# A change to a kernel

A Trainium2 kernel in raw Bass. Each change is traced through the code before it is run; then its result is given, and at the end why.

## The inputs

From the reference program:

~~~python
D_MODEL = 1024
BATCH = 1
SEQ = 256
DEPTH = 2
GRID_W = 64
CTX_LEN = 256
N_MIXERS = 3
Q_BLOCK = 128
ROPE_THETA = 10000.0
NORM_EPS = 1e-6
N_MOD = 6
MLA_HEADS = 8
MLA_Q_LORA = 512
MLA_KV_LORA = 256
MLA_NOPE = 128
MLA_ROPE = 64
MLA_V = 128
CONV_WIDTH = 3
CONV_DIM = D_MODEL
GQA_HEADS = 16
GQA_KV_HEADS = 8
GQA_HEAD_DIM = 128
MOE_GROUPS = 4
MOE_EXPERTS_PER_GROUP = 8
MOE_EXPERTS = MOE_GROUPS * MOE_EXPERTS_PER_GROUP
MOE_TOP_K = 2
MOE_FF = 512
MOE_BLOCK = 128
N_A_LAYERS = DEPTH // 2
N_B_LAYERS = DEPTH - N_A_LAYERS
RMS_EPS = 1e-6
GATED_NORM_EPS = 1e-5
SSM_EXPAND = 2
SSM_D_INNER = SSM_EXPAND * D_MODEL
SSM_HEAD_DIM = 64
SSM_N_HEADS = SSM_D_INNER // SSM_HEAD_DIM
SSM_N_GROUPS = 8
SSM_D_STATE = 128
SSM_CONV = 4
SSM_CHUNK = 128
SSM_CONV_DIM = SSM_D_INNER + 2 * SSM_N_GROUPS * SSM_D_STATE
SSM_IN_DIM = SSM_D_INNER + SSM_CONV_DIM + SSM_N_HEADS
ATT_PATTERNS = ((128, 1), (512, 4), (2048, 16))
ATT_N_GROUPS = len(ATT_PATTERNS)
ATT_HEAD_DIM = 128
def setup_inputs(seed=0):
    out = dict(first_inputs(seed))
    for name, value in second_inputs(seed + 1).items():
        if name != "x":
            out[name + "_2"] = value
    return out
def setup_inputs(seed=0):
    import zlib
    import numpy as np
    out = dict(_drawn_inputs(seed))
    spreads = {}
    factors = {'mla_g_q': 8.0,
     'mla_g_kv': 5.9,
     'a_norm_2': 3.796,
     'ssm_conv_b_2': 4.102,
     'ssm_d_2': 53.328,
     'ssm_norm_2': 5.718,
     'kv_norm_2': 8.0,
     'b_norm_2': 8.0,
     'ffn_norm_2': 5.367}
    for name, (base, spread) in spreads.items():
        noise = np.random.default_rng([zlib.crc32(name.encode()), seed]).standard_normal(out[name].shape)
        drawn = base * np.exp(spread * noise) if base else spread * noise
        out[name] = __import__('jax').numpy.asarray(drawn.astype(out[name].dtype))
    for name, factor in factors.items():
        out[name] = (out[name] * factor).astype(out[name].dtype)
    return out
~~~

## The kernel

This version passes the check below. Parts that the changes do not touch are left out, as marked.

~~~python
import itertools
from contextlib import ExitStack
import numpy as np
import concourse.bass as bass
from concourse import mybir
from concourse.alu_op_type import AluOpType as ALU
F32 = mybir.dt.float32
F32R = mybir.dt.float32r
I32 = mybir.dt.int32
U32 = mybir.dt.uint32
ACT = mybir.ActivationFunctionType
AX = mybir.AxisListType
P = 128
# ... lines 14 to 18 left out
KD = D // P
# ... lines 20 to 23 left out
MLA_HEADS = 8
# ... lines 25 to 31 left out
GROUPS = 4
PER_GROUP = 8
ROUTES = 1 + GROUPS
EXPERTS = GROUPS * PER_GROUP
FF = 512
KF = FF // P
# ... lines 38 to 49 left out
ATT_HEADS = 8
# ... lines 51 to 67 left out
    at, out = 0, {}
# ... lines 69 to 75 left out
    at, out = 0, {}
# ... lines 77 to 80 left out
MATS = ["ident", "ones_1024", "ones_512", "ones_256", "ones", "before", "upto"]
# ... lines 82 to 86 left out
    def up(self, *key):
        self.n += self.step
        if key:
            self.mark(*key)
        return self.sem, self.step
    def mark(self, *key):
        assert self.known or key not in self.values, key
        assert not self.known or self.values[key] == self.n, key
        self.values[key] = self.n
    def at(self, *key):
        return self.sem, self.values[key] if self.known else 1
# ... lines 98 to 103 left out
        self.engine, self.passed = engine, {}
    def wait_ge(self, sem, value):
        if value > self.passed.get(sem, 0):
            self.passed[sem] = value
            self.engine.wait_ge(sem, value)
# ... lines 109 to 117 left out
class Arena:
    def __init__(self, tensor, size, rounded):
        self.tensor, self.size, self.at, self.rounded = tensor, size, 0, rounded
    def take_twins(self, *shape):
        at = self.at
        plain = self.take(*shape)
        self.at = at
        return plain, self.take(*shape, tensor=self.rounded)
    def take_rounded(self, *shape):
        return self.take(*shape, tensor=self.rounded)
    def take(self, *shape, tensor=None):
        n = int(np.prod(shape))
        view = shaped((tensor or self.tensor)[:, self.at:self.at + n], shape)
        self.at += n
        assert self.at <= self.size, (self.at, self.size)
        return view
# ... lines 134 to 145 left out
        self.psum, self.first, self.table = psum, first, {}
        self.restart()
    def restart(self):
        self.turn, self.held, self.emptied = 0, set(), [self.first] * len(self.psum)
# ... lines 150 to 153 left out
        (before, name), self.emptied[b], self.table[key] = self.emptied[b], (signal, key), b
# ... lines 155 to 159 left out
    def of(self, *key):
        return self.psum[self.table[key]]
# ... lines 162 to 164 left out
        self.slots, self.rounded = zip(*[k.twins(f"ring_{i}", [P, SLOT]) for i in range(RING)])
# ... lines 166 to 183 left out
class Chunk:
# ... lines 185 to 211 left out
    def round_scalar(self, e, w):
# ... lines 213 to 215 left out
        e.activation(ring.rounded[(self.number + 1) % RING][:, 0:n].bitcast(F32R), ring.slots[self.number % RING][:, 0:n],
                     ACT.Copy).then_inc(*self.k.act.up("high", self.name))
# ... lines 218 to 223 left out
    def round_piece_scalar(self, e, w, q):
# ... lines 225 to 227 left out
        e.activation(ring.rounded[(self.number + 1) % RING][:, cols].bitcast(F32R), ring.slots[self.number % RING][:, cols],
                     ACT.Copy).then_inc(*self.k.act.up("high", self.name, q))
# ... lines 230 to 244 left out
        self.first = name[-1] * n_k
# ... lines 246 to 257 left out
class Modulation:
    def __init__(self, k, layer, first, steps, row):
        self.k, self.layer, self.first, self.end, self.row = k, layer, first, first + steps, row
# ... lines 261 to 265 left out
    def step_tensor(self, e, w, at, turn=True):
        k, chunk = self.k, self.chunks[at]
        bank, emptied = k.banks.next(k.act, "mod row", self.layer, at)
# ... lines 269 to 280 left out
        bank, emptied = k.banks.next(k.dve, "mod part", self.layer, at)
# ... lines 282 to 288 left out
    def step_scalar(self, e, w, at):
# ... lines 290 to 293 left out
        bank = k.banks.of("mod row", self.layer, at)
        e.activation(self.row(at), bank[:, :], ACT.Copy).then_inc(*k.act.up("mod row", self.layer, at))
# ... lines 296 to 314 left out
class Squares:
# ... lines 316 to 320 left out
    def square_scalar(self, e, w, n, value, ready):
        k = self.k
        w.wait_ge(*ready)
        if n >= len(self.buffers):
            w.wait_ge(*k.pe.at("sum", self.name, n - len(self.buffers)))
        self.square(e, n, value).then_inc(*k.act.up("square", self.name, n))
    def open_tensor(self, e, w):
        k = self.k
        _, emptied = k.banks.next(k.act, "root", self.name)
        k.banks.hold("root", self.name)
        w.wait_ge(*emptied)
    def sum(self, e, n, final):
        buf = self.buffers[n % len(self.buffers)]
        return e.matmul(self.k.banks.of("root", self.name)[:, 0:self.T], self.k.mat(f"ones_{D}"), buf, start=n == 0, stop=final)
    def tile_tensor(self, e, w, n, final):
        k = self.k
        w.wait_ge(*k.act.at("square", self.name, n))
        self.sum(e, n, final).then_inc(*k.pe.up("sum", self.name, n))
# ... lines 339 to 343 left out
class PooledSquares(Squares):
# ... lines 345 to 348 left out
    def square_scalar(self, e, w, n, value, ready):
        k = self.k
        if n == 0:
            e.activation(k.root_of_one[:, self.number:self.number + 1], k.mat("ones")[:, 0:1], ACT.Sqrt).then_inc(*k.act.up())
# ... lines 353 to 364 left out
    def tile_tensor(self, e, w, n, final):
        k = self.k
        if final:
            bank = k.banks.of("root", self.name)[:, 0:self.T]
            w.wait_ge(*k.pool.at("added", self.name, n - 1))
            e.matmul(bank, k.mat(f"ones_{D}"), self.total, start=True, stop=False)
            w.wait_ge(*k.act.at("square", self.name, n))
            e.matmul(bank, k.mat(f"ones_{D}"), self.buffers[n % 2], start=False, stop=True
                     ).then_inc(*k.pe.up("sums", self.name))
            k.banks.drop("root", self.name)
class Kernel:
    def __init__(self, nc, ctx, a):
# ... lines 377 to 380 left out
        self.constants = self.counted("constants_landed", 16)
        self.psum = [ctx.enter_context(nc.psum_tensor(f"bank_{i}", [P, BANK], F32)) for i in range(8)]
        self.banks = Banks(self.psum, (self.constants, ("constants",)))
        self.ring = Ring(self)
# ... lines 385 to 391 stand in the diff
        self.mod = self.sb("mod", [P, 2, N_MOD * KD, 2])
        self.gain = self.sb("gain", [P, 2, 2, KD, 2])
        self.silu_cond = self.sb("silu_cond", [P, KD, 32])
        self.root_of_one, self.n_pooled = self.sb("root_of_one", [P, 8]), 0
        self.twice = self.sb("twice", [P, 2, KD])
        self.arena_size = 17488
        self.arena_tensor, self.arena_rounded = self.twins("arena", [P, self.arena_size])
    def counted(self, name, step=1):
        self.signals.append(Signal(self.ctx.enter_context(self.nc.semaphore(name)), step))
        return self.signals[-1]
    def sb(self, name, shape, dt=F32):
        return self.ctx.enter_context(self.nc.sbuf_tensor(name, shape, dt))
    def twins(self, name, shape):
        at = -(-self.nc.sbuf_base // 32) * 32
        plain = self.sb(name, shape)
        return plain, self.nc.alloc_sbuf_tensor_at(name + "_rounded", shape, F32, offset=at)
# ... lines 408 to 410 left out
        at, shape = self.layout[name]
        return shaped(self.cols[:, at:at + int(np.prod(shape))], shape)
    def row(self, name):
# ... lines 414 to 420 stand in the diff
        w.wait_ge(*self.dve.at("end", name))
        w.wait_ge(*self.pool.at("end", name))
# ... lines 423 to 427 left out
    def product(self, e, out, lhs, rhs, n_k):
        for k in range(n_k):
# ... lines 430 to 436 stand in the diff
            w.wait_ge(*ready[a])
            for k in range(n_k):
# ... lines 439 to 443 left out
            ends.append(end)
        return ends
    def linear3_tensor(self, e, w, chunk, tag, first, n, values, n_k, T, empties, tiles=None, after=None):
# ... lines 447 to 479 left out
    def first_tiles_tensor(self, e, w, chunk, tag, n, values, n_k, T, empties, tiles, pieces=False):
        outs, (high,), (low,) = [], chunk.high(), chunk.low()
        for t in range(n):
            bank, emptied = self.banks.next(empties(t), tag, t)
            w.wait_ge(*emptied)
            outs.append((bank[:, 0:T], (tag, t), slice(t * P, (t + 1) * P)))
# ... lines 486 to 488 left out
        bank, emptied = self.banks.next(self.act, "root", name)
# ... lines 490 to 518 left out
    def norm_parts_scalar(self, e, w, tag, value, high, chunk=None):
        for k in range(KD):
            w.wait_ge(*self.dve.at(tag, "value", k))
            e.activation(high(k).bitcast(F32R), value(k), ACT.Copy).then_inc(*self.act.up(tag, "high", k))
# ... lines 523 to 526 left out
    def modulated_parts_vector(self, e, w, tag, layer, T, high, low, chunk=None):
# ... lines 528 to 534 left out
        for k in range(KD):
            for c, cols in halves:
                e.scalar_tensor_tensor(self.A[:, k, cols], self.X[:, k, cols], self.gain[:, layer, 0, k, c:c + 1],
# ... lines 538 to 552 left out
    def gated_vector(self, e, w, tag, m, T, layer, j):
        out = self.banks.of(tag, m)
        w.wait_ge(*self.pe.at(tag, m))
        for c in range(T // SEQ):
            cols = slice(c * SEQ, (c + 1) * SEQ)
            end = e.scalar_tensor_tensor(self.X[:, m, cols], out[:, cols], self.mod[:, layer, j * KD + m, c:c + 1],
                                         self.X[:, m, cols], ALU.mult, ALU.add)
            end.then_inc(*self.dve.up())
        self.dve.mark(tag, m)
    def plain_vector(self, e, w, tag, m):
        w.wait_ge(*self.pe.at(tag, m))
        e.tensor_tensor(self.X[:, m, 0:SEQ], self.banks.of(tag, m)[:, 0:SEQ], self.X[:, m, 0:SEQ], ALU.add
                        ).then_inc(*self.dve.up(tag, m))
class Start:
    def __init__(self, k):
        self.k = k
    def sync(self, e, w):
        k, a = self.k, self.k.a
        e.dma_start(k.X[:, :, 0:SEQ], a["xT"].rearrange("(k p) t -> p k t", p=P)).then_inc(*k.constants.up())
        e.dma_start(k.X[:, :, SEQ:SEQ + CTX], a["ctxT"].rearrange("(k p) t -> p k t", p=P)).then_inc(*k.constants.up())
# ... lines 573 to 581 stand in the diff
        w.wait_ge(*self.k.constants.at("constants"))
        w.wait_ge(*self.k.act.at("silu cond"))
    def vector(self, e, w):
        w.wait_ge(*self.k.constants.at("constants"))
    def gpsimd(self, e, w):
        k = self.k
        e.memset(k.silu_cond[:, :, :], 0.0).then_inc(*k.pool.up("cond zero"))
        w.wait_ge(*k.constants.at("constants"))
def k_flat(view):
    return view.rearrange("p a b -> p (a b)")
class Mla:
# ... lines 593 to 595 left out
        ar = k.arena()
        self.CQ = ar.take(4, SEQ)
        ar.at = 0
        self.S = [[ar.take(BANK) for _ in range(2)] for _ in range(2)]
# ... lines 600 to 614 left out
        self.first = Modulation(k, 0, 0, 4, lambda at: early[at % 2])
# ... lines 616 to 648 left out
        for at in range(4):
# ... lines 650 to 652 left out
        for at in (4, 5):
            self.rest.fetch(e, w, at)
        self.w_ukv.fetch(e, w)
        for at in range(6, 10):
# ... lines 657 to 659 left out
        for at in range(1, 6):
            self.next_layer.fetch(e, w, at)
        self.k.ring.skip()
        for at in range(6, 10):
# ... lines 664 to 670 left out
        pe, act, dve, banks = k.pe, k.act, k.dve, k.banks
        k.mean_tensor(e, w, "mla in", k.A, KD, T, D)
        for at in range(4):
# ... lines 674 to 798 left out
    def scalar(self, e, w):
        k, T = self.k, self.T
        pe, act, dve, banks = k.pe, k.act, k.dve, k.banks
        for at, n, view in ((0, SEQ, self.cos), (SEQ, SEQ, self.sin), (2 * SEQ, P, self.rot)):
            e.dma_start(view, k.a["tables"][:, at:at + n]).then_inc(*self.tables.up())
        self.tables.mark("tables")
        for i in range(KD):
            e.activation(k.A[:, i, 0:T], k.X[:, i, 0:T], ACT.Square).then_inc(*act.up("square", "mla in", i))
        k.root_scalar(e, w, "mla in", T)
        for at in range(4):
# ... lines 809 to 832 left out
        e.activation(self.raw, banks.of("ckv", 2)[:, :], ACT.Copy).then_inc(*act.up("ckv", 2))
        scale = float(MLA_NOPE + MLA_ROPE) ** -0.5
        def query(c, t):
            dst = self.QN[:, 4 * c + t, :] if t < 4 else self.QR[:, 2 * c + t - 4, :]
            w.wait_ge(*pe.at("uq", c, t))
            e.activation(dst, banks.of("uq", c, t)[:, 0:SEQ], ACT.Copy, scale=scale).then_inc(*act.up("uq", c, t))
# ... lines 839 to 881 left out
    def vector(self, e, w):
        k, T = self.k, self.T
        pe, act, dve, pool, banks = k.pe, k.act, k.dve, k.pool, k.banks
        k.root_vector(e, w, "mla in", T)
        for at in range(4):
# ... lines 887 to 938 left out
        w.wait_ge(*pool.at("kpe zero"))
# ... lines 940 to 972 left out
        last = MLA_HEADS - 1
# ... lines 974 to 976 left out
        for h in range(MLA_HEADS):
            if h == last:
# ... lines 979 to 989 left out
        for modulation, at in self.reduced_at[MLA_HEADS]:
            modulation.step_vector(e, w, at)
        self.next_layer.close_vector(e, w)
        values(last - 1)
        values(last)
# ... lines 995 to 999 left out
    def gpsimd(self, e, w):
        e.memset(self.KPE, 0.0).then_inc(*self.k.pool.up("kpe zero"))
        self.squares.add_gpsimd(e, w)
        self.k.pool.mark("end", "mla")
class Moe:
    def __init__(self, k, layer, T, cap, before):
        self.k, self.layer, self.T, self.cap, self.before, a = k, layer, T, cap, before, k.a
        self.NT = NT = T // P
# ... lines 1008 to 1011 left out
            ("matmul", 1), ("scalar", 1), ("vector", 1), ("gpsimd", 1), ("landed", 16))}
        self.flag = k.sb(f"flag_{layer}", [P, 1])
# ... lines 1014 to 1021 stand in the diff
        n_log = GROUPS + EXPERTS
        self.W = k.X[:, :, SEQ + layer * n_log:SEQ + (layer + 1) * n_log]
        mod_rows = [ar.take(512), ar.take(512)]
        self.last_steps = Modulation(k, layer, 10, 2, lambda at: mod_rows[at % 2])
        of_routes = lambda view: view.rearrange("p t (g e) -> p t g e", g=ROUTES)
# ... lines 1027 to 1033 stand in the diff
        self.back = [ar.take(T) for _ in range(2)]
        self.xt = [ar.take(KD, TEAM * cap) for _ in range(2)]
        self.h, self.ht = [ar.take(FF) for _ in range(2)], [ar.take(KF, cap) for _ in range(2)]
        self.y = [ar.take(BANK) for _ in range(2)]
        self.squares = Squares(k, ("moe", layer), SEQ, [ar.take(SEQ) for _ in range(KD)], k.twice[:, 0, :] if layer else None)
        self.gate, self.up = (a[n][layer].rearrange("x (h p j) n -> x p h j n", h=2, p=P) for n in ("moe_w_gate", "moe_w_up"))
        self.down = a["moe_w_down"][layer].rearrange("x (p k) n -> x p k n", p=P)
        self.gates, self.ups, self.downs = [], [], []
        for x in range(EXPERTS):
            for name, view, to in (("gate", self.gate, self.gates), ("up", self.up, self.ups)):
                to.append([Half(k, (name, layer, x, n), KD // 2, view[x][:, n, :, :]) for n in range(2)])
            self.downs.append([Half(k, ("down", layer, x, n), KF // 2, self.down[x][:, n * KF // 2:(n + 1) * KF // 2, :])
                               for n in range(2)])
        self.key = ("moe", layer)
    def sync(self, e, w):
        for at in (10, 11):
# ... lines 1050 to 1068 left out
        at = x % TEAM * self.cap
        return self.xt[x // TEAM % 2][:, :, at:at + self.cap]
    def acc(self, kk):
        return self.k.banks.of(self.key, "acc", kk // 2)[:, kk % 2 * SEQ:(kk % 2 + 1) * SEQ]
    def gather_tensor(self, e, out, tile, hot, mine):
        feats = slice(tile * P, (tile + 1) * P)
        for t in range(self.NT):
            for f in (self.f_high, self.f_low):
                end = e.matmul(out, f[:, t, feats].bitcast(F32R), mine[:, t, hot].bitcast(F32R),
                               start=t == 0 and f is self.f_high, stop=t == self.NT - 1 and f is self.f_low)
        return end
    def back_tensor(self, e, bank, x):
        for t in range(self.NT):
            end = self.k.turn(e, bank[:, t * P:(t + 1) * P], self.share[x][:, t, :])
        return end
    def turn_h_tensor(self, e, bank, x):
        cap = self.cap
        rows = self.h[x][0:cap, :].rearrange("r (p k) -> r k p", k=KF)
        for i in range(KF):
            end = self.k.turn(e, bank[:, i * cap:(i + 1) * cap], rows[:, i, :], cap)
        return end
    def gate_up_tensor(self, e, bank, xt, n, gate, up):
        cap, ends = self.cap, [None, None]
        for j in range(KD // 2):
            for i, (weights, rows) in enumerate(((gate, slice(cap, 2 * cap)), (up, slice(0, cap)))):
                ends[i] = e.matmul(bank[rows, :], xt[:, n * KD // 2 + j, :], weights[:, j, :],
                                   start=n == 0 and j == 0, stop=n == 1 and j == KD // 2 - 1)
        return ends
    def down_tensor(self, e, bank, x, tiles, weights):
        cap = self.cap
        for i, k in enumerate(tiles):
            for n in range(2):
# ... lines 1101 to 1116 stand in the diff
        pe, act, dve, pool, banks = k.pe, k.act, k.dve, k.pool, k.banks
        for at in (10, 11):
# ... lines 1119 to 1121 left out
        bank, emptied = banks.next(dve, key, "logits")
        w.wait_ge(*emptied)
        w.wait_ge(*self.router.at("router"))
        for t in range(NT):
# ... lines 1126 to 1130 left out
        for t in range(NT):
# ... lines 1132 to 1137 left out
        self.last_steps.turn_tensor(e, w, 10)
        self.last_steps.close_tensor(e, w)
# ... lines 1140 to 1160 stand in the diff
            w.wait_ge(*emptied)
            w.wait_ge(*dve.at(key, "f low"))
# ... lines 1163 to 1187 left out
        def down(x):
# ... lines 1189 to 1191 left out
            for half in self.downs[x]:
                w.wait_ge(*half.landed())
                tiles = range(half.first, half.first + half.n_k)
# ... lines 1195 to 1203 stand in the diff
            gate_up(x)
            if x == 0:
# ... lines 1206 to 1215 left out
        self.squares.open_tensor(e, w)
# ... lines 1217 to 1220 left out
        for b in range(KD // 2):
            banks.drop(key, "acc", b)
        pe.mark("end", key)
    def scalar(self, e, w):
        k, layer, T, NT, cap, key = self.k, self.layer, self.T, self.NT, self.cap, self.key
        pe, act, dve, banks = k.pe, k.act, k.dve, k.banks
# ... lines 1227 to 1232 left out
        for at in (10, 11):
# ... lines 1234 to 1236 left out
        for t in range(NT):
            for half in range(2):
                w.wait_ge(*pe.at(key, "row", t, half))
                e.activation(self.feats(self.f_high, t, half).bitcast(F32R), self.row_bank(t, half), ACT.Copy
# ... lines 1241 to 1253 left out
        def result(x):
            w.wait_ge(*pe.at(key, "y", x))
            if x >= 2:
                w.wait_ge(*pe.at(key, "sum", x - 2))
            e.activation(self.y[x % 2], banks.of(key, "y", x)[:, :], ACT.Copy).then_inc(*act.up(key, "y", x))
# ... lines 1259 to 1266 left out
        else:
            e.activation(k.root_of_one[:, 7:8], k.mat("ones")[:, 0:1], ACT.Sqrt).then_inc(*act.up())
# ... lines 1269 to 1276 left out
    def vector(self, e, w):
        k, layer, T, NT, cap, key = self.k, self.layer, self.T, self.NT, self.cap, self.key
        pe, act, dve, banks = k.pe, k.act, k.dve, k.banks
# ... lines 1280 to 1291 left out
        for n in range(2):
            e.tensor_scalar(self.slots[:, n * cap:(n + 1) * cap], count[:, 0:cap], 1.0, None, ALU.add).then_inc(*dve.up())
# ... lines 1294 to 1301 left out
        logits = banks.of(key, "logits")[:, 0:NT * n_log].rearrange("p (t n) -> p t n", n=n_log)
# ... lines 1303 to 1305 left out
        def tt(out, x, y, op, *name):
            w.wait_ge(*dve.now())
            e.tensor_tensor(out, x, y, op).then_inc(*dve.up(*name))
        def reduced(out, x, op=ALU.add):
            w.wait_ge(*dve.now())
            e.tensor_reduce(out, x, AX.X, op).then_inc(*dve.up())
# ... lines 1312 to 1314 left out
        def lower(t, half):
# ... lines 1316 to 1318 left out
            dve.mark(key, "f low") if (t, half) == (NT - 1, 1) else None
        def first_max(out):
            reduced(top, score, ALU.max)
            tt(eq, score, along(top, PER_GROUP), ALU.is_equal)
            tt(eq, eq, across(across(k.row("first_8"), ROUTES), NT), ALU.mult)
            reduced(top, eq, ALU.max)
            tt(out, eq, along(top, PER_GROUP), ALU.is_equal)
        reduced(top, prob, ALU.max)
        tt(prob, prob, along(top, PER_GROUP), ALU.subtract, key, "shifted")
# ... lines 1328 to 1330 left out
        tt(prob, prob, along(total, PER_GROUP), ALU.mult)
        tt(score, prob, across(self.bias, NT), ALU.add)
        first_max(hot[0])
        w.wait_ge(*dve.now())
        e.scalar_tensor_tensor(score, hot[0], -BIG, score, ALU.mult, ALU.add).then_inc(*dve.up())
        first_max(hot[1])
        in_group = along(hot[0][:, :, 0, 0:GROUPS], PER_GROUP)
# ... lines 1338 to 1344 stand in the diff
                tt(eq, prob, hot[j], ALU.mult)
                reduced(self.weight[j], eq)
        def shared():
            tt(total, self.weight[0], self.weight[1], ALU.add)
            inverse(total)
            tt(total, total, self.weight[0][:, :, 0:1].broadcast_to([P, NT, ROUTES]), ALU.mult)
            for j in range(2):
                tt(self.weight[j], self.weight[j], total, ALU.mult)
        def tables():
            for j, out in enumerate((self.tmp, by_token[:, 1])):
                tt(out.rearrange("p t (g e) -> p t g e", g=GROUPS), chosen[j], along(self.weight[j][:, :, 1:], PER_GROUP), ALU.mult)
            tt(by_token[:, 1], by_token[:, 1], self.tmp, ALU.add)
        lower(0, 0)
        lower(0, 1)
# ... lines 1359 to 1367 stand in the diff
            for t in range(NT):
                e.tensor_tensor(self.mine[team % 2][:, t, :].rearrange("p (x s) -> p x s", x=TEAM).bitcast(F32R),
                                across(self.slots[:, 0:cap], TEAM), along(self.table[:, team * TEAM:(team + 1) * TEAM, 0, t], cap),
                                ALU.is_equal).then_inc(*dve.up(key, "mine", team, t))
            dve.mark(key, "mine", team)
        def shares(x):
            if x >= 2:
                w.wait_ge(*pe.at(key, "back", x - 2))
            for t in range(NT):
                e.scalar_tensor_tensor(self.share[x % 2][:, t, :], self.slots, self.table[:, x, 0, t:t + 1],
                                       self.table[:, x, 1, t:t + 1].broadcast_to([P, P]), ALU.is_equal, ALU.mult
                                       ).then_inc(*dve.up(key, "share", x, t))
            dve.mark(key, "share", x)
        w.wait_ge(*dve.now())
        places_of(0)
        lower(1, 0)
        lower(1, 1)
        def turned_back(x):
            w.wait_ge(*pe.at(key, "back", x))
            if x >= 2:
                w.wait_ge(*pe.at(key, "sum", x - 2))
            e.tensor_copy(self.back[x % 2], banks.of(key, "back", x)[:, 0:T]).then_inc(*dve.up(key, "back", x))
# ... lines 1390 to 1399 left out
        for at in (10, 11):
            self.last_steps.step_vector(e, w, at)
        for part, between in enumerate((weights, shared, tables, lambda: self.last_steps.close_vector(e, w))):
            turned_x(0, part)
# ... lines 1404 to 1409 stand in the diff
        w.wait_ge(*dve.now())
        e.tensor_copy(self.flag[:, :].bitcast(I32), self.most).then_inc(*dve.up(key, "flag"))
# ... lines 1412 to 1424 left out
        w.wait_ge(*pe.at(key, "sum", EXPERTS - 1))
        for m in range(KD):
            self.out_vector(e, m).then_inc(*dve.up(key, "out", m))
            if m % 2:
                dve.mark(key, "acc", m // 2)
# ... lines 1430 to 1433 left out
    def out_vector(self, e, m):
        k, at = self.k, self.k.X[:, m, 0:self.T]
# ... lines 1436 to 1442 stand in the diff
    def more_begin(self, e):
        e.wait_ge(*self.k.dve.at(self.key, "out", KD - 1))
# ... lines 1445 to 1449 left out
    def more_banks(self):
        held = [self.k.banks.table[(self.key, "acc", b)] for b in range(KD // 2)]
        return [self.k.psum[b] for b in range(8) if b not in held]
    def more_views(self):
        slots = self.k.ring.slots
        return [slots[0], slots[1], slots[2]]
# ... lines 1456 to 1472 left out
    def more_tensor(self, e):
        if isinstance(e, Count):
            return
        matmul, (rows, turned, x_turned, spare) = self.more["matmul"].sem, self.more_banks()
        gate, up, down = (view.rearrange("p (k n) -> p k n", k=n) for view, n in zip(self.more_views(), (KD, KD, KF)))
        def awake():
            e.matmul(spare[:, 0:2], self.k.mat("ident"), self.k.mat("ident")[:, 0:2], start=True, stop=True)
        with e.If(self.more_flag(e) > 0):
            self.more_begin(e)
            for n in range(self.n_blocks - 1):
                with e.Fori(0, EXPERTS, 1) as x:
# ... lines 1484 to 1494 left out
                    for half in range(2):
                        tiles = slice(half * KD // 2, (half + 1) * KD // 2)
                        end = self.gate_up_tensor(e, rows, self.rows_of(0), half, gate[:, tiles, :], up[:, tiles, :])[1]
# ... lines 1498 to 1501 left out
                    e.wait_ge(*self.more_count("scalar", it, 2))
                    awake()
# ... lines 1504 to 1511 stand in the diff
            awake()
            for m in range(KD):
                end = self.squares.sum(e, m, m == KD - 1)
            end.then_inc(matmul, 1)
    def more_scalar(self, e):
        if isinstance(e, Count):
            return
        scalar, cap, (rows, turned, x_turned, _) = self.more["scalar"].sem, self.cap, self.more_banks()
        with e.If(self.more_flag(e) > 0):
            self.more_begin(e)
            for n in range(self.n_blocks - 1):
                with e.Fori(0, EXPERTS, 1) as x:
                    it = x + n * EXPERTS
                    e.wait_ge(*self.more_count("matmul", it, 2))
                    e.activation(self.h[0][0:cap, :], rows[cap:2 * cap, :], ACT.Silu).then_inc(scalar, 1)
                    e.wait_ge(*self.more_count("matmul", it, 3))
                    e.activation(k_flat(self.ht[0]), turned[:, 0:KF * cap], ACT.Copy).then_inc(scalar, 1)
                    e.wait_ge(*self.more_count("matmul", it, 4))
                    e.activation(self.y[0], x_turned[:, :], ACT.Copy).then_inc(scalar, 1)
                    e.wait_ge(*self.more_count("vector", it, 6))
            for m in range(KD):
                self.squares.square(e, m, self.k.X[:, m, 0:self.T]).then_inc(scalar, 1)
            e.wait_ge(*self.more_count("matmul", (self.n_blocks - 1) * EXPERTS, 1))
    def more_vector(self, e):
        if isinstance(e, Count):
            return
        vector, cap, (rows, turned, x_turned, _) = self.more["vector"].sem, self.cap, self.more_banks()
        with e.If(self.more_flag(e) > 0):
            self.more_begin(e)
            for n in range(self.n_blocks - 1):
                first = float((n + 1) * cap)
                with e.Fori(0, EXPERTS, 1) as x:
                    it = x + n * EXPERTS
                    e.wait_ge(*self.more_count("gpsimd", it, 1))
                    for t in range(self.NT):
                        e.tensor_scalar(self.mine[0][:, t, 0:cap].bitcast(F32R), self.slots[:, 0:cap], first,
                                        self.column[:, 0, t:t + 1], ALU.add, ALU.is_equal)
                        end = e.tensor_scalar(self.share[0][:, t, :], self.slots, first, self.column[:, 0, t:t + 1],
# ... lines 1550 to 1552 left out
                    for t in range(self.NT):
# ... lines 1554 to 1561 left out
                    e.tensor_tensor(h, h, rows[0:cap, :], ALU.mult).then_inc(vector, 1)
# ... lines 1563 to 1579 left out
class Conv:
    def __init__(self, k, before):
        self.k, self.before, a = k, before, k.a
        ar = k.arena()
# ... lines 1584 to 1598 left out
        act, dve, banks = k.act, k.dve, k.banks
# ... lines 1600 to 1603 left out
        for chunk, (part, first) in zip(self.w_in[1:], self.tiles[1:]):
# ... lines 1605 to 1615 left out
    def scalar(self, e, w):
        k, T = self.k, SEQ
        pe, act, dve, banks, taps = k.pe, k.act, k.dve, k.banks, k.col("conv_w")
# ... lines 1619 to 1622 left out
        def halve(m):
            w.wait_ge(*dve.at(("conv", 0), m))
            e.activation(self.Z_high[:, m, :].bitcast(F32R), self.Z[:, m, :], ACT.Copy).then_inc(*act.up("z high", m))
        for n, (part, first) in enumerate(self.tiles):
            (self.w_in + self.w_out)[n + 1].round_scalar(e, w)
            for m in range(first, first + 4):
                if part == 1:
                    w.wait_ge(*pe.at(("conv", 1), m))
                    e.activation(self.C[:, m, :], banks.of(("conv", 1), m)[:, 0:T], ACT.Copy).then_inc(*act.up(("conv", 1), m))
# ... lines 1632 to 1646 left out
        pe, act, dve, pool, banks, taps = k.pe, k.act, k.dve, k.pool, k.banks, k.col("conv_w")
# ... lines 1648 to 1655 left out
        for n, (part, first) in enumerate(self.tiles):
# ... lines 1657 to 1688 left out
class Ssm:
    def __init__(self, k, before):
        self.k, self.before, a = k, before, k.a
        self.NC = NC = SEQ // CHUNK
        self.steps = SSM_G * NC
        ar = k.arena()
        (self.Z, self.Z_low), (self.XBC, self.XBC_rounded) = ar.take_twins(NC, D_INNER), ar.take_twins(32, SEQ)
        self.pad = SSM_CONV - 1
        self.PB, self.acc = ar.take(4, SEQ + self.pad), ar.take(4, SEQ)
# ... lines 1698 to 1741 left out
        bank, emptied = k.banks.next(k.act, "ssm dt heads")
# ... lines 1743 to 1748 left out
        bank, emptied = k.banks.next(k.dve, "ssm dt")
# ... lines 1750 to 1754 left out
    def sums_tensor(self, e, w):
        k = self.k
        bank, emptied = k.banks.next(k.dve, "ssm sums")
# ... lines 1758 to 1761 left out
        e.matmul(bank[:, P:P + HEADS], k.mat("ones"), self.adt[:, 0, :], start=True, stop=True).then_inc(*k.pe.up("ssm sums"))
# ... lines 1763 to 1780 left out
    def scores_tensor(self, e, w, s):
# ... lines 1782 to 1784 left out
        bank, emptied = k.banks.next(k.act, "cb", s)
# ... lines 1786 to 1789 left out
        bank, emptied = k.banks.next(k.dve, "decay", s)
        w.wait_ge(*emptied)
        w.wait_ge(*k.pool.at("ramp", s))
        e.matmul(bank[:, :], k.mat("ones"), self.R[s % 2], start=True, stop=True).then_inc(*k.pe.up("decay", s))
    def z_tensor(self, e, w, s):
        k, pe, banks = self.k, self.k.pe, self.k.banks
# ... lines 1796 to 1801 left out
        bank, parts, values = banks.of("ssm z", n, c), (chunk.high()[0], chunk.low()[0]), self.by_tokens(c)
# ... lines 1803 to 1817 left out
        k, pe, banks = self.k, self.k.pe, self.k.banks
        grp, c = divmod(s, self.NC)
        bank, emptied = banks.next(k.dve, "diag", s)
# ... lines 1821 to 1929 left out
    def scalar(self, e, w):
        k, NC, T = self.k, self.NC, SEQ
        pe, act, dve, pool, banks = k.pe, k.act, k.dve, k.pool, k.banks
# ... lines 1933 to 1939 left out
        e.activation(self.w_dt_high.bitcast(F32R), self.w_dt, ACT.Copy).then_inc(*act.up("ssm dt high"))
# ... lines 1941 to 1984 left out
        for q in range(2):
            w.wait_ge(*pe.at("bt", q))
            e.activation(self.BT[:, q * 512:(q + 1) * 512], banks.of("bt", q)[:, :], ACT.Copy).then_inc(*act.up("bt", q))
        def scores(s):
# ... lines 1989 to 1991 left out
            e.activation(self.CB[s % 2], banks.of("cb", s)[:, 0:P], ACT.Copy).then_inc(*act.up("cb", s))
# ... lines 1993 to 2019 left out
        for s in range(self.steps):
# ... lines 2021 to 2027 left out
            if c == 0:
# ... lines 2029 to 2031 left out
                e.activation(self.PREV, banks.of("state", grp)[:, 0:256], ACT.Copy).then_inc(*act.up("state", grp))
# ... lines 2033 to 2060 left out
    def vector(self, e, w):
        k, NC, T = self.k, self.NC, SEQ
        pe, act, dve, pool, banks = k.pe, k.act, k.dve, k.pool, k.banks
# ... lines 2064 to 2077 left out
        def tt(out, x, y, op, *name):
            w.wait_ge(*dve.now())
            e.tensor_tensor(out, x, y, op).then_inc(*dve.up(*name))
# ... lines 2081 to 2259 left out
class Ffn:
    def __init__(self, k, layer, before):
        self.k, self.layer, self.before, self.key, a = k, layer, before, ("ffn", layer), k.a
        ar = k.arena()
        self.pad = FFN_CONV - 1
        (self.H, self.H_low), self.H_high = ar.take_twins(KFF, SEQ), ar.take_rounded(KFF, SEQ)
        self.PB, self.acc = ar.take(4, 2, SEQ + self.pad), ar.take(4, 2, SEQ)
# ... lines 2267 to 2283 left out
        k, T, key = self.k, SEQ, self.key
        pe, act, dve, pool, banks = k.pe, k.act, k.dve, k.pool, k.banks
        k.meet(w, self.before)
        first = self.w_up[0]
# ... lines 2288 to 2312 left out
        for n, (chunk, (first, n_k)) in enumerate(zip(self.w_down, self.down)):
# ... lines 2314 to 2332 left out
    def scalar(self, e, w):
        k, T, key = self.k, SEQ, self.key
        pe, act, dve, pool, banks = k.pe, k.act, k.dve, k.pool, k.banks
        k.meet(w, self.before)
        k.norm_parts_scalar(e, w, key, lambda i: k.A[:, i, 0:T], self.x_parts[0])
        def make_h(m):
            s = m % 4
            w.wait_ge(*dve.at(key, "taps", m))
            e.activation(self.acc[:, s, 0, :], self.acc[:, s, 0, :], ACT.Silu).then_inc(*act.up(key, "silu", m))
            w.wait_ge(*pool.at(key, "h", m))
            e.activation(self.H_high[:, m, :].bitcast(F32R), self.H[:, m, :], ACT.Copy).then_inc(*act.up(key, "h high", m))
        w.wait_ge(*pool.at(key, "pads"))
        for m in range(KFF):
# ... lines 2346 to 2360 left out
            else:
                w.wait_ge(*pe.at(key, "up", m))
                e.activation(self.PB[:, s, :, self.pad:], banks.of(key, "up", m)[:, :].rearrange("p (j t) -> p j t", j=2),
                             ACT.Copy).then_inc(*act.up(key, "up", m))
# ... lines 2365 to 2377 left out
        k, T, key = self.k, SEQ, self.key
        pe, act, dve, pool, banks = k.pe, k.act, k.dve, k.pool, k.banks
# ... lines 2380 to 2411 left out
    def gpsimd(self, e, w):
        k, key = self.k, self.key
# ... lines 2414 to 2416 left out
        for m in range(KFF):
            s = m % 4
            w.wait_ge(*act.at(key, "silu", m))
            e.tensor_tensor(self.H[:, m, :], self.acc[:, s, 0, :], self.acc[:, s, 1, :], ALU.mult).then_inc(*pool.up(key, "h", m))
# ... lines 2421 to 2425 left out
class Dilated:
    def __init__(self, k, before):
        self.k, self.before, a, T = k, before, k.a, SEQ
        self.tables = k.counted("rotary_landed", 16)
        ar = k.arena()
# ... lines 2431 to 2436 left out
        self.S, self.PT = [ar.take(n) for n in self.widths], [ar.take(n) for n in self.widths]
        self.small = ar.take(3, 2)
        plain, rounded = (x.rearrange("p k t -> p (k t)") for x in (k.A, k.A_rounded))
# ... lines 2440 to 2482 left out
    def tensor(self, e, w):
        k, T = self.k, SEQ
        pe, act, dve, banks = k.pe, k.act, k.dve, k.banks
# ... lines 2486 to 2619 left out
        last = ATT_HEADS - 1
# ... lines 2621 to 2639 left out
        pe, act, dve, banks = k.pe, k.act, k.dve, k.banks
# ... lines 2641 to 2696 left out
    def vector(self, e, w):
        k, T, R = self.k, SEQ, ROPE_DIM
        pe, act, dve, banks = k.pe, k.act, k.dve, k.banks
# ... lines 2700 to 2714 left out
        def tops(h, q):
# ... lines 2716 to 2724 left out
            e.tensor_reduce(self.small[:, 0, q:q + 1], self.S[q], AX.X, ALU.max, negate=True).then_inc(*dve.up("att top", h, q))
# ... lines 2726 to 2758 left out
        last = ATT_HEADS - 1
# ... lines 2760 to 2781 left out
        self.k, self.before = k, before
# ... lines 2783 to 2852 left out
def _constants():
    f = np.float32
    i = np.arange(P)
    mats = np.stack([np.eye(P, dtype=f), np.full((P, P), 1 / 1024, f), np.full((P, P), 1 / 512, f),
# ... lines 2857 to 2884 left out
def _vectors(v):
# ... lines 2886 to 2897 left out
    rows = {"first_4": np.arange(GROUPS, 0, -1, dtype=f), "first_8": np.arange(PER_GROUP, 0, -1, dtype=f),
# ... lines 2899 to 2922 left out
~~~

## The check

Each version is built for the chip and then run in the instruction-level simulator with its race detector on. The run must end, and the outputs must be finite and agree with the reference within bounds. A version can fail by a data race, a semaphore race, a deadlock, NaN or inf, wrong values, a read of memory that it has not written, or a refusal by the build. The simulator fills memory that was never written with NaN and refuses most reads of bytes that still belong to an earlier tile.

## Change 1, to the kernel above

~~~diff
--- before.py
+++ after.py
@@ -385,7 +385,7 @@
         self.layout, ncol = column_layout()
         self.row_at, nrow = row_layout()
         self.cols, self.rows = self.sb("cols", [P, ncol]), self.sb("rows", [P, nrow])
-        self.mats = self.sb("mats", [P, len(MATS), P])
+        self.mats_plain, self.mats_rounded = self.twins("mats", [P, len(MATS), P])
         self.X = self.sb("residual", [P, KD, SEQ + CTX])
         self.A, self.A_rounded = self.twins("normed", [P, KD, SEQ + CTX])
         self.rstd = self.sb("rstd", [P, SEQ + CTX])
@@ -414,7 +414,9 @@
         at, n = self.row_at[name]
         return self.rows[:, at:at + n]
     def mat(self, name):
-        return self.mats[:, MATS.index(name), :]
+        return self.mats_rounded[:, MATS.index(name), :]
+    def mat_rounded(self, name):
+        return self.mats_rounded[:, MATS.index(name), :].bitcast(F32R)
     def meet(self, w, name):
         w.wait_ge(*self.pe.at("end", name))
         w.wait_ge(*self.act.at("end", name))
@@ -430,7 +432,7 @@
             end = e.matmul(out, lhs(k), rhs(k), start=k == 0, stop=k == n_k - 1)
         return end
     def turn(self, e, out, in_, rows=P):
-        return e.transpose(out, in_, self.mats[0:rows, 0, 0:rows])
+        return e.transpose(out, in_, self.mats_rounded[0:rows, 0, 0:rows])
     def product3(self, e, w, out, weights, values, n_k, ready, tiles=None, weights_move=False, start=True, stop=True):
         ends = []
         for n, (a, b) in enumerate(((0, 0), (0, 1), (1, 0))):
@@ -573,9 +575,10 @@
     def scalar(self, e, w):
         k, a = self.k, self.k.a
         e.dma_start(k.cols[:, :], a["cols"]).then_inc(*k.constants.up())
-        e.dma_start(k.mats[:, :, :], a["mats"]).then_inc(*k.constants.up())
+        e.dma_start(k.mats_plain[:, :, :], a["mats"]).then_inc(*k.constants.up())
         e.dma_start(k.rows[:, :], a["rows"].broadcast_to([P, a["rows"].shape[1]])).then_inc(*k.constants.up("constants"))
         w.wait_ge(*k.constants.at("constants"))
+        e.activation(k.mats_rounded[:, :, :].bitcast(F32R), k.mats_plain[:, :, :], ACT.Copy).then_inc(*k.act.up("mats rounded"))
         w.wait_ge(*k.pool.at("cond zero"))
         e.activation(k.silu_cond[:, :, 0:2], k.col("cond"), ACT.Silu).then_inc(*k.act.up("silu cond"))
     def tensor(self, e, w):
@@ -1014,8 +1017,7 @@
         ar = k.arena()
         self.table = ar.take(EXPERTS, 2, NT)
         self.column = ar.take(2, NT)
-        self.slots, self.zero = ar.take(P), ar.take(P)
-        self.zeros_by = k.mats[:, 0:4, :].rearrange("p m n -> p (m n)")
+        self.slots = ar.take(P)
         self.f_high, self.f_low = ar.take_rounded(NT, D), ar.take_rounded(NT, D)
         self.weight = [ar.take(NT, ROUTES) for _ in range(2)]
         self.chosen = ar.take(2, NT * EXPERTS)
@@ -1027,7 +1029,7 @@
         self.prob, self.score, self.eq, *self.hot = (of_routes(ar.take(NT, ROUTES * PER_GROUP)) for _ in range(5))
         self.top, self.total = ar.take(NT, ROUTES), ar.take(NT, ROUTES)
         self.bias = ar.take(ROUTES, PER_GROUP)
-        self.both, self.tmp = ar.take(NT, EXPERTS), ar.take(NT, EXPERTS)
+        self.both_rounded, self.tmp = ar.take_rounded(NT, EXPERTS), ar.take(NT, EXPERTS)
         self.loads, self.most = ar.take(EXPERTS), ar.take(1)
         self.mine = [ar.take_rounded(NT, TEAM * cap) for _ in range(2)]
         self.share = [ar.take(NT, P) for _ in range(2)]
@@ -1101,16 +1103,13 @@
                 end = e.matmul(bank[n * cap:(n + 1) * cap, :], self.ht[x][:, k, :], weights[:, i, n * 512:(n + 1) * 512],
                                start=k == 0, stop=k == KF - 1)
         return end
-    def open_tensor(self, e):
-        for b in range(KD // 2):
-            e.matmul(self.k.banks.of(self.key, "acc", b)[:, :], self.zero, self.zeros_by, start=True, stop=False)
-    def sum_tensor(self, e, x, last):
+    def sum_tensor(self, e, x, first, last):
         cap = self.cap
         for i in range(KD // 2):
             for n in range(2):
                 kk, rows = n * KD // 2 + i, slice(n * cap, (n + 1) * cap)
                 end = e.matmul(self.acc(kk), self.y[x][rows, i * P:(i + 1) * P], self.back[x][rows, :],
-                               start=False, stop=last and kk % 2 == 1)
+                               start=first and kk % 2 == 0, stop=last and kk % 2 == 1)
         return end
     def tensor(self, e, w):
         k, layer, T, NT, key = self.k, self.layer, self.T, self.NT, self.key
@@ -1140,21 +1139,16 @@
         bank, emptied = banks.next(dve, key, "ranks")
         w.wait_ge(*emptied)
         w.wait_ge(*dve.at(key, "both"))
-        for t in range(NT):
-            out = bank[:, t * EXPERTS:(t + 1) * EXPERTS]
-            for s in range(t):
-                e.matmul(out, k.mat("ones"), self.both[:, s, :], start=s == 0, stop=False)
-            e.matmul(out, k.mat("before"), self.both[:, t, :], start=t == 0, stop=True)
-        out = bank[:, NT * EXPERTS:(NT + 1) * EXPERTS]
-        for t in range(NT):
-            end = e.matmul(out, k.mat("ones"), self.both[:, t, :], start=t == 0, stop=t == NT - 1)
-        end.then_inc(*pe.up(key, "ranks"))
-        w.wait_ge(*pool.at(key, "zero"))
+        both, n = self.both_rounded.bitcast(F32R), NT * EXPERTS
+        e.matmul(bank[:, 0:n], k.mat_rounded("before"), both.rearrange("p t x -> p (t x)"), start=True, stop=False)
+        e.matmul(bank[:, EXPERTS:n], k.mat_rounded("ones"), both[:, 0, :], start=False, stop=False).then_inc(*pe.up(key, "ranks"))
+        e.matmul(bank[:, n:2 * n], k.mat_rounded("ones"), both.rearrange("p t x -> p (t x)"), start=False, stop=True
+                 ).then_inc(*pe.up(key, "loads"))
+        acc_emptied = []
         for b in range(KD // 2):
             _, emptied = banks.next(dve, key, "acc", b)
             banks.hold(key, "acc", b)
-            w.wait_ge(*emptied)
-        self.open_tensor(e)
+            acc_emptied.append(emptied)
         def gather(team, part):
             cap = self.cap
             bank, emptied = banks.next(dve, key, "xt", team, part)
@@ -1195,9 +1189,12 @@
                 self.down_tensor(e, bank, x % 2, tiles, half.view()).then_inc(*pe.up("half free", half.number))
             pe.mark(key, "y", x)
         def add(x):
+            if x == 0:
+                for emptied in acc_emptied:
+                    w.wait_ge(*emptied)
             w.wait_ge(*act.at(key, "y", x))
             w.wait_ge(*dve.at(key, "back", x))
-            self.sum_tensor(e, x % 2, x == EXPERTS - 1).then_inc(*pe.up(key, "sum", x))
+            self.sum_tensor(e, x % 2, x == 0, x == EXPERTS - 1).then_inc(*pe.up(key, "sum", x))
         for part in range(KD // 2):
             gather(0, part)
         for x in range(EXPERTS):
@@ -1338,7 +1335,8 @@
         chosen = [self.chosen[:, j, :].rearrange("p (t g e) -> p t g e", t=NT, g=GROUPS) for j in range(2)]
         for j in range(2):
             tt(chosen[j], hot[j][:, :, 1:, :], in_group, ALU.mult)
-        tt(self.both.rearrange("p t e -> p (t e)"), self.chosen[:, 0, :], self.chosen[:, 1, :], ALU.add, key, "both")
+        tt(self.both_rounded.rearrange("p t e -> p (t e)").bitcast(F32R), self.chosen[:, 0, :], self.chosen[:, 1, :], ALU.add,
+           key, "both")
         by_token = self.table.rearrange("p x w t -> p w t x")
         def weights():
             for j in range(2):
@@ -1359,9 +1357,8 @@
         bank = banks.of(key, "ranks")
         w.wait_ge(*pe.at(key, "ranks"))
         w.wait_ge(*dve.now())
-        e.scalar_tensor_tensor(by_token[:, 0], bank[:, 0:NT * EXPERTS].rearrange("p (t x) -> p t x", t=NT), 1.0, self.both,
+        e.scalar_tensor_tensor(by_token[:, 0], bank[:, 0:NT * EXPERTS].rearrange("p (t x) -> p t x", t=NT), 1.0, self.both_rounded,
                                ALU.add, ALU.mult).then_inc(*dve.up())
-        e.tensor_copy(self.loads, bank[:, NT * EXPERTS:(NT + 1) * EXPERTS]).then_inc(*dve.up(key, "ranks"))
         def places_of(team):
             if team >= 2:
                 w.wait_ge(*pe.at(key, "xt", team - 2, KD // 2 - 1))
@@ -1404,6 +1401,9 @@
             between()
         w.wait_ge(*dve.now())
         shares(0)
+        w.wait_ge(*pe.at(key, "loads"))
+        e.tensor_reduce(self.loads, bank[:, NT * EXPERTS:2 * NT * EXPERTS].rearrange("p (t x) -> p x t", t=NT), AX.X, ALU.add
+                        ).then_inc(*dve.up(key, "ranks"))
         reduced(self.most, self.loads, ALU.max)
         w.wait_ge(*dve.now())
         e.tensor_scalar(self.most, self.most, -float(cap), 0.0, ALU.add, ALU.max).then_inc(*dve.up())
@@ -1436,7 +1436,6 @@
         return e.scalar_tensor_tensor(at, self.acc(m), k.mod[:, self.layer, 5 * KD + m, 0:1], at, ALU.mult, ALU.add)
     def gpsimd(self, e, w):
         self.k.meet(w, self.before)
-        e.memset(self.zero, 0.0).then_inc(*self.k.pool.up(self.key, "zero"))
         w.wait_ge(*self.k.dve.at(self.key, "flag"))
         self.more_gpsimd(e)
         self.k.pool.mark("end", self.key)
@@ -1504,8 +1503,7 @@
                     self.down_tensor(e, x_turned, 0, range(KF), down).then_inc(matmul, 1)
                     e.wait_ge(*self.more_count("scalar", it, 3))
                     awake()
-                    self.open_tensor(e)
-                    self.sum_tensor(e, 0, True).then_inc(matmul, 1)
+                    self.sum_tensor(e, 0, True, True).then_inc(matmul, 1)
                     e.wait_ge(*self.more_count("vector", it, 6))
                     awake()
             e.wait_ge(*self.more_count("scalar", (self.n_blocks - 1) * EXPERTS, KD))
~~~

### Trace

1. Hunks in order.
- Constructor: `mats` becomes the twins `mats_plain` and `mats_rounded`, [128, 7, 128], at one offset.
- `mat`, `mat_rounded`, `turn`: all read `mats_rounded`.
- `Start.scalar`: the DMA fills the plain twin, then an ACT Copy writes the rounded one and increments `act`.
- `Moe.__init__`: `zero` and `zeros_by` go, and later arena takes move down 128 words. `both` becomes `both_rounded`.
- `open_tensor` goes. `sum_tensor` gains `first`.
- `Moe.tensor`: ranks and loads come from three F32R matmuls with increments "ranks" and "loads". The pool "zero" wait goes. The acc `emptied` waits move into `add(0)`.
- `Moe.vector`: `both_rounded` is written as F32R. The loads copy leaves its early place, and a later `tensor_reduce` carries the dve key "ranks".
- `Moe.gpsimd`: the memset goes. `more_tensor`: no open, `sum_tensor(e, 0, True, True)`.

2. Are the rounded constants written before their first read? The DMA writes `mats_plain`. ACT waits for `constants`, then copies 7*128 = 896 elements per partition onto the same bytes, element by element. The printed fills (identity, 1/1024, 1/512) are powers of two or zero, so rounding keeps them. The tensor side of `Start` has `w.wait_ge(*self.k.act.at("silu cond"))`, and that activation follows the Copy on ACT, whose queue the Trainium skill (TensorE page) calls strict FIFO. PE reads are closed there. ACT's own read is `k.mat("ones")[:, 0:1]` in `PooledSquares`, reached after ACT has waited on PE results that themselves stand behind "silu cond". Left-out readers cannot be judged.

3. Removed zero operand: its readers were `open_tensor` and nothing else printed. Its wait `pool.at(key, "zero")` goes with its memset. The arena shrinks by 128 words, so the assertion cannot newly fail through this.

4. Shapes of the rank matmuls. `acc(kk)` is SEQ = 256 columns wide and `back` is T wide, so T = 256, NT = 2, n = 64. Matmul 1 writes columns 0:64 with `before`. Matmul 2 writes `bank[:, 32:64]`, 32 columns, from `both[:, 0, :]`, 32 columns. That adds tile 0's totals to tile 1's ranks, as the old s loop did. Matmul 3 writes 64:128 with `start=False`. Matmul 1's start cleared the bits of the whole 2 KiB bank, so those columns are overwritten. The 0/1 values are exact. `tensor_reduce` over `p (t x) -> p x t` sums two tiles into 32 loads, which equals the old result. Operands are F32R on both sides, and the writer of `both_rounded` bitcasts to F32R. Values close.

5. Accumulators without the zero matmul. With KD = 8, i = 0 gives kk = 0, 4 (banks acc 0 and 2, start); i = 1 gives kk = 1, 5 (same banks, no start); i = 2 gives 2, 6 (banks 1 and 3, start); i = 3 gives 3, 7. Each bank sees its even half first, with start at x = 0, and its odd half finds clear bits and overwrites. For x = 1 to 31 every write adds. The n = 0 rows write only banks 0 and 1, the n = 1 rows only banks 2 and 3, so different row groups never share a bank. The overflow loop uses the same order with both flags true. Moving the `emptied` waits to `add(0)` still puts them before the first acc write.

6. Is the ranks bank shared in time? "ranks" is incremented by matmul 2, while matmul 3 writes columns 64:128 of the same bank on all partitions. DVE waits for `pe.at(key, "ranks")` and reads columns 0:64. Its wait for "loads" comes much later, after `shares(0)`. No printed line orders matmul 3 before that first read. The PSUM page says any PE write with a VectorE read in one bank and quadrant collides, disjoint columns included. DVE issues `lower(0, 0)` and `lower(0, 1)` after writing both and before this read, so the overlap is possible rather than forced. This is an open hazard.

7. Who frees the ranks bank? PE takes it by `banks.next(dve, key, "ranks")`, so its next user waits for the dve mark "ranks". Formerly that mark sat right after the table read, before any `turned_x`. Now it is on the `tensor_reduce` after `shares(0)`.
Allocation, calling the ranks bank r of 8: acc 0..3 take four other banks and are held. `more_banks` confirms that four of eight remain outside acc, and r is one of them. The selecting lines of `next` are left out, but `self.turn` and `self.held` give a rotation that skips held banks. With r+1..r+4 held, `gather(0, 0)` takes r+5, `gather(0, 1)` r+6, `gather(0, 2)` r+7, and `gather(0, 3)` takes r. Any other held bank would only bring r round sooner.

8. Does the fourth gather wait on something behind itself? PE runs `for part in range(KD // 2): gather(0, part)`, four parts, each with `w.wait_ge(*emptied)`. At part 3 `emptied` is (dve, "ranks").
DVE runs its loop over `weights, shared, tables, close_vector`: part 0 `turned_x(0, 0)`, part 1 `turned_x(0, 1)`, part 2 `turned_x(0, 2)`, part 3 `turned_x(0, 3)`. Only afterwards come `shares(0)`, the "loads" wait and the reduce that marks "ranks". The body of `turned_x` is left out, but it must consume the bank of xt part 3, which was handed out with a dve release, so it needs PE's increment for that part.
PE therefore holds at gather(0, 3) for a dve value that DVE issues only after gather(0, 3) is done. The wait helper does not skip it, since that value exceeds everything PE passed before.

9. Could another order free it? PE's queue is issued in program order around a semaphore wait, and DVE's likewise, so neither side can jump ahead. Parts 0 to 2 use banks other than r and go through. "loads" is already incremented, which does not help, because DVE never reaches its wait. The cycle does not depend on timing or on the overflow flag, and is met in the first Moe layer. In the old order the mark came before `turned_x(0, 0)`, so the same rotation was harmless.

10. Weighing. Constants, rounding, shapes, start flags and acc waits close. Two faults remain: the unordered matmul 3 against the DVE read in one bank, which timing may hide, and the cycle between the fourth gather and the delayed release of the ranks bank, which every schedule meets if the rotation is as its fields suggest. The certain one ranks first. The forecast is that the run stops in the first Moe with PE waiting on dve "ranks" and DVE on xt part 3.

Verdict before the run: it deadlocks (chance of passing: 10 in 100).

### Result

The version failed with a data race.

~~~text
PsumBankConflict: PSUM bank conflict (core 0): DVE READ(bank_6) and the earlier PE WRITE(bank_6) both use PSUM bank 6, partitions 0-31, and nothing orders them: the earlier instruction is PE instruction #960 and engine DVE is only synchronized with PE instructions through #959.
Prior Instruction I-2363 :  PE Matmult out=[dt.float32@bank_6_set+64:[[512, 128], [1, 64]]] in=[dt.float32r@arena_rounded_57_set+5988:[[17488, 128], [1, 64]], dt.float32r@mats_rounded_55_set+512:[[896, 128], [1, 128]]] start_tensor_calc=False stop_tensor_calc=True tile_size=(128, 128) tile_position=(0, 0)  update:S[matmul_done]++1
Current Instruction I-16724 : DVE TensorScalarPtr wait:S[vector_done]>=217 out=[dt.float32@arena_set:[[17488, 128], [1, 2], [4, 32]]] in=[dt.float32@bank_6_set:[[512, 128], [1, 64]], 1, dt.float32@arena_rounded_57_set+5988:[[17488, 128], [1, 64]]] op0=AluOpType.add reverse0=False op1=AluOpType.mult reverse1=False apply_transpose=False is_tensor_scalar_addr=False is_scalar_tensor_tensor=True is_tensor_tensor_scan=False negate_second_output=False  update:S[vector_done]++1
~~~

## Trying a fix

Step 6 found it: PE #960 is matmul 3, writing bank_6 columns 64:128; "ranks" sits on #959, matmul 2, so I-16724 reads 0:64 unordered. "ranks" must follow matmul 3. Step 8's likely cycle also requires the bank's release before `turned_x(0, 0)`, so the reduce moves early.

~~~diff
--- before.py
+++ after.py
@@ -1142,7 +1142,7 @@
         both, n = self.both_rounded.bitcast(F32R), NT * EXPERTS
         e.matmul(bank[:, 0:n], k.mat_rounded("before"), both.rearrange("p t x -> p (t x)"), start=True, stop=False)
-        e.matmul(bank[:, EXPERTS:n], k.mat_rounded("ones"), both[:, 0, :], start=False, stop=False).then_inc(*pe.up(key, "ranks"))
+        e.matmul(bank[:, EXPERTS:n], k.mat_rounded("ones"), both[:, 0, :], start=False, stop=False)
         e.matmul(bank[:, n:2 * n], k.mat_rounded("ones"), both.rearrange("p t x -> p (t x)"), start=False, stop=True
-                 ).then_inc(*pe.up(key, "loads"))
+                 ).then_inc(*pe.up(key, "ranks"))
         acc_emptied = []
         for b in range(KD // 2):
@@ -1360,4 +1360,6 @@
         e.scalar_tensor_tensor(by_token[:, 0], bank[:, 0:NT * EXPERTS].rearrange("p (t x) -> p t x", t=NT), 1.0, self.both_rounded,
                                ALU.add, ALU.mult).then_inc(*dve.up())
+        e.tensor_reduce(self.loads, bank[:, NT * EXPERTS:2 * NT * EXPERTS].rearrange("p (t x) -> p x t", t=NT), AX.X, ALU.add
+                        ).then_inc(*dve.up(key, "ranks"))
         def places_of(team):
             if team >= 2:
@@ -1402,7 +1404,4 @@
         w.wait_ge(*dve.now())
         shares(0)
-        w.wait_ge(*pe.at(key, "loads"))
-        e.tensor_reduce(self.loads, bank[:, NT * EXPERTS:2 * NT * EXPERTS].rearrange("p (t x) -> p x t", t=NT), AX.X, ALU.add
-                        ).then_inc(*dve.up(key, "ranks"))
         reduced(self.most, self.loads, ALU.max)
         w.wait_ge(*dve.now())
~~~

The one PE increment now follows all three rank matmuls, so both DVE reads of the bank are ordered after them. The DVE mark "ranks" again precedes the first `turned_x`, so the fourth gather can obtain the bank. `loads` is written earlier but read only after a `dve.now()` wait, and no arena space is added. The remaining risk is a fault in the accumulator rewrite or in left-out lines that this race hid, which seems small. Chance of passing: 84 in 100.

The patched version passed the check.

The run confirms that the printed race is gone and nothing behind it fails the check; the patched version was not run on a chip. Moving "ranks" cures it and gives up matmul 3's overlap with the table read; the patch also gives up the late reduce, which the race did not require. "must follow matmul 3" is too strong: a DVE wait for "loads" before the table read would give the same order, though no run tested it. "also requires the bank's release before `turned_x(0, 0)`" is false: in step 8's account, anywhere before `turned_x(0, 3)` serves. That account guesses at left-out lines, and no run tested the move alone.

## Why change 1 failed

The rule is the PSUM page's: a TensorE write and a VectorE read in one bank and quadrant must be ordered, whatever columns they touch. Before the change, "ranks" stood on the last matmul into the bank, through `end.then_inc(*pe.up(key, "ranks"))`. The TensorE page says matmuls complete in program order, so that one increment covered them all.

On a chip the page says the hardware does not arbitrate, raises `PSUM_COLLISION`, and mostly gives a colliding reader wrong data. Whether the two instructions overlap in a given execution depends on timing.

The trace in hindsight. Step 6 found the exact pair and left it as an open hazard, but called the overlap "possible rather than forced", and step 10 ranked it below the cycle. The check names a race detector, so possible overlap was not the measure; the missing edge was. Program order also settled the ranking: DVE's read of the rank columns stands before the first `turned_x(0, part)`, so it precedes any block at the fourth gather.

Steps 7 to 9 said the cycle "does not depend on timing", but it rested on the rotation in `next` and on `turned_x`, both of which the trace itself noted as left out. Step 10's "certain" therefore went beyond the evidence. Step 2 also named only the ACT read of `k.mat("ones")` in `PooledSquares`, although `Moe.scalar` prints another, into `k.root_of_one[:, 7:8]`; the failure does not turn on it. The failing run neither confirms nor refutes the cycle. In the patched version the dve "ranks" mark comes before every `turned_x`, so that cycle cannot form there, and its pass does not show whether it existed.

To carry over. When several matmuls fill one PSUM bank and the increment moves off the last of them, check that each read is ordered with every write to the bank in the quadrants it reads, whatever the columns: the reader's wait covers the write, or the write waits for the read. Rank a missing order that the printed lines show above a cycle that needs unseen lines.
